# A change to a kernel

A Trainium2 kernel in Tile. Each change is traced through the code before it is run; then its result is given, and at the end why.

## The inputs

From the reference program:

~~~python
D_MODEL = 1024
BATCH = 1
SEQ = 512
DEPTH = 2
GLA_HEADS = 4
GLA_DK = 64
GLA_DV = 128
GLA_RANK = 16
GLA_TAU = 16.0
GLA_CHUNK = 64
DIFF_HEADS = 4
DIFF_DH = 64
DIFF_DV = 2 * DIFF_DH
Q_BLOCK = 128
A_QK = GLA_HEADS * GLA_DK
A_V = GLA_HEADS * GLA_DV
B_QK = DIFF_HEADS * 2 * DIFF_DH
B_V = DIFF_HEADS * DIFF_DV
EVEN_IN = 2 * A_QK + 2 * A_V + GLA_RANK + 2 * B_QK + B_V
EVEN_MIX = A_V + B_V
DIL_PATTERNS = ((128, 1), (512, 4), (2048, 16))
DIL_GROUPS = 3
DIL_HEADS = 4
DIL_DH = 128
ODD_IN = DIL_GROUPS * 3 * DIL_HEADS * DIL_DH
ODD_MIX = DIL_HEADS * DIL_DH
D_FF = 2816
CONV_W = 3
EPS = 1e-6
N_EVEN = (DEPTH + 1) // 2
N_ODD = DEPTH // 2
kernel_name = "hybrid_gla_diffattn_dilated_convffn"
_drawn_inputs = setup_inputs
def setup_inputs(seed: int = 0) -> dict:
    key = jax.random.key(seed)
    ks = iter(jax.random.split(key, 32))
    nrm = lambda shape, scale: jax.random.normal(next(ks), shape, jnp.float32) * scale
    gain = lambda shape: 1.0 + nrm(shape, 0.02)
    return {
        "x": nrm((BATCH, SEQ, D_MODEL), 1.0),
        "norm_mix": gain((DEPTH, D_MODEL)),
        "norm_ffn": gain((DEPTH, D_MODEL)),
        "ev_w_in": nrm((N_EVEN, D_MODEL, EVEN_IN), D_MODEL ** -0.5),
        "ev_w_a2": nrm((N_EVEN, GLA_RANK, A_QK), GLA_RANK ** -0.5),
        "ev_b_a": nrm((N_EVEN, A_QK), 0.1),
        "ev_gla_gain": gain((N_EVEN, GLA_DV)),
        "ev_dq_gain": gain((N_EVEN, DIFF_DH)),
        "ev_dk_gain": gain((N_EVEN, DIFF_DH)),
        "ev_lq1": nrm((N_EVEN, DIFF_DH), 0.1),
        "ev_lk1": nrm((N_EVEN, DIFF_DH), 0.1),
        "ev_lq2": nrm((N_EVEN, DIFF_DH), 0.1),
        "ev_lk2": nrm((N_EVEN, DIFF_DH), 0.1),
        "ev_diff_gain": gain((N_EVEN, DIFF_DV)),
        "ev_w_out": nrm((N_EVEN, EVEN_MIX, D_MODEL), EVEN_MIX ** -0.5),
        "od_w_in": nrm((N_ODD, D_MODEL, ODD_IN), D_MODEL ** -0.5),
        "od_q_gain": gain((N_ODD, DIL_DH)),
        "od_k_gain": gain((N_ODD, DIL_DH)),
        "od_w_out": nrm((N_ODD, ODD_MIX, D_MODEL), ODD_MIX ** -0.5),
        "ffn_w_up": nrm((DEPTH, D_MODEL, 2 * D_FF), D_MODEL ** -0.5),
        "ffn_conv_w": nrm((DEPTH, CONV_W, 1, 2 * D_FF), CONV_W ** -0.5),
        "ffn_conv_b": nrm((DEPTH, 2 * D_FF), 0.01),
        "ffn_w_down": nrm((DEPTH, D_FF, D_MODEL), D_FF ** -0.5),
    }
def setup_inputs(seed=0):
    import zlib
    import numpy as np
    out = dict(_drawn_inputs(seed))
    spreads = {}
    factors = {'norm_ffn': 3.058,
     'ev_b_a': 3.018,
     'ev_gla_gain': 6.433,
     'ev_dq_gain': 4.656,
     'ev_dk_gain': 5.064,
     'ev_lq1': 6.298,
     'ev_lk1': 8.0,
     'ev_diff_gain': 4.884,
     'od_q_gain': 8.0,
     'od_k_gain': 8.0,
     'ffn_conv_b': 6.316,
     'ev_lq2': 8.0,
     'ev_lk2': 8.0}
    for name, (base, spread) in spreads.items():
        noise = np.random.default_rng([zlib.crc32(name.encode()), seed]).standard_normal(out[name].shape)
        drawn = base * np.exp(spread * noise) if base else spread * noise
        out[name] = __import__('jax').numpy.asarray(drawn.astype(out[name].dtype))
    for name, factor in factors.items():
        out[name] = (out[name] * factor).astype(out[name].dtype)
    return out
~~~

## The kernel

This version passes the check below.

~~~python
import heapq
from contextlib import ExitStack
import numpy as np
import concourse.bass as bass
import concourse.tile as tile
from concourse import mybir
from concourse._compat import with_exitstack
F32 = mybir.dt.float32
F32R = mybir.dt.float32r
I32 = mybir.dt.int32
AF = mybir.ActivationFunctionType
ALU = mybir.AluOpType
AX = mybir.AxisListType
PSUM = bass.MemoryType.PSUM
P = 128
S = 512
D = 1024
DC = D // P
NT = S // P
DFF = 2816
NF = DFF // P
EPS = 1e-6
NEG = -1e30
C_ID, C_LT, C_SM = 0, P, 2 * P
C_KEEP = C_SM + 8
C_E0, C_E1, C_B, C_SU, C_W0, C_W1, C_W2, C_MC, C_MB, C_MC2, C_MD = (C_KEEP + i * P for i in range(11))
C_N = C_MD + P
def constants():
    i = np.arange(P)
    col, row = i[None, :], i[:, None]
    same = (row // 64) == (col // 64)
    c = np.zeros((P, C_N), np.float32)
    c[:, C_ID:C_ID + P] = np.eye(P)
    c[:, C_E0:C_E0 + P] = np.where((col < 64) & (row <= col), -1 / 16, 0)
    c[:, C_E1:C_E1 + P] = np.where(col < 64, np.where((row > col) & (row < 64), 1 / 16, 0),
                                   np.where((row >= 64) & (row <= col), -1 / 16, 0))
    c[:, C_B:C_B + P] = np.where(same & (row <= col), 1 / 16, 0)
    c[:, C_SU:C_SU + P] = np.where(row > col, 1 / 16, 0)
    c[:, C_MC:C_MC + P] = np.where(col > row, NEG, 0)
    trow, tcol = (4 * (v % 32) + v // 32 for v in (row, col))
    c[:, C_MC2:C_MC2 + P] = np.where(tcol > trow, NEG, 0)
    c[:, C_MB:C_MB + P] = np.where(tcol < trow, NEG, 0)
    c[:, C_MD:C_MD + P] = np.where((row % 4 == col % 4) & (col <= row), 0, NEG)
    c[:, C_LT:C_LT + P] = np.where(row <= col, 1, 0)
    c[:, C_SM + 0] = 1 / 16
    c[:, C_SM + 1] = np.where(i < 64, 1 / 16, 0)
    c[:, C_SM + 2] = np.where(i < 64, 1, 0)
    c[:, C_SM + 3] = np.where(i < 64, 0.125, 0)
    c[:, C_SM + 4] = np.where(i < 64, 0, 0.125)
    c[:, C_SM + 5] = 1.0
    c[:, C_SM + 6] = EPS
    return c
GROUPS = ((0, 8), (8, 8), (16, 6))
LEAD = 2
HOME = 64
def weight_slabs():
    slabs = []
    def tok(w, c0, n):
        nk = 2 if n == 512 else 4
        slabs.extend((w, 0, k * P, nk, c0, n) for k in range(0, DC, nk))
    def ffn(i):
        for gi, (f0, n) in enumerate(GROUPS):
            for j in range(f0 + (gi > 0), f0 + n + (gi < 2)):
                slabs.extend(("ffn_w_up", i, 0, DC, half + j * P, P) for half in (0, DFF))
            slabs.extend(("ffn_w_down", i, f0 * P, n, c * P, P) for c in range(DC))
    for c0, n in ((2576, 512), (1552, 512), (2064, 512), (0, 512), (1280, 272), (512, 512), (1024, 256)):
        tok("ev_w_in", c0, n)
    for r0 in (512, 0):
        slabs.extend(("ev_w_out", 0, r0, 4, c0, 256) for c0 in range(0, D, 256))
    ffn(0)
    for g, kind in ((0, 0), (0, 1), (1, 0), (1, 1), (2, 0), (2, 1), (0, 2), (1, 2), (2, 2)):
        tok("od_w_in", g * 1536 + kind * 512, 512)
    slabs.extend(("od_w_out", 0, 0, 4, c0, 256) for c0 in range(0, D, 256))
    ffn(1)
    return slabs
def lay_out(a):
    def cols(v):
        return np.moveaxis(v.reshape(*v.shape[:-1], -1, P), -1, 0).reshape(P, -1)
    two = [np.tile(a[k], 2) for k in ("ev_dq_gain", "ev_dk_gain")]
    one = [a[k] for k in ("ev_gla_gain", "ev_diff_gain", "od_q_gain", "od_k_gain")]
    conv = np.concatenate([a["ffn_conv_w"][:, :, 0], a["ffn_conv_b"][:, None]], axis=1)
    weights = [a[w][i, r0:r0 + nk * P, c0:c0 + n].reshape(nk, P, n).transpose(1, 0, 2).ravel()
               for w, i, r0, nk, c0, n in weight_slabs()]
    return {
        "xT": a["x"][0].T.reshape(DC, P, S),
        "weights": np.concatenate(weights),
        "prm": np.concatenate([cols(v) for v in [a["norm_mix"], a["norm_ffn"]] + one + two] + [cols(conv)], axis=1),
        "lqk": np.stack([a[k] for k in ("ev_lq1", "ev_lk1", "ev_lq2", "ev_lk2")]).reshape(1, 4, 64),
        "wa2": np.concatenate([a["ev_w_a2"][0], a["ev_b_a"].reshape(1, -1)]),
        "consts": constants(),
    }
@with_exitstack
def trunk_kernel(ctx: ExitStack, tc: tile.TileContext, x, weights, params, lqks, w_a2, consts, out):
    nc = tc.nc
    V, A, G, T = nc.vector, nc.scalar, nc.gpsimd, nc.tensor
    per = ctx.enter_context(tc.tile_pool(name="per", bufs=1))
    wp = ctx.enter_context(tc.tile_pool(name="wp", bufs=2))
    sm = ctx.enter_context(tc.tile_pool(name="sm", bufs=4))
    tmp = ctx.enter_context(tc.tile_pool(name="tmp", bufs=2))
    ps = ctx.enter_context(tc.tile_pool(name="ps", bufs=8, space=PSUM))
    dr = ctx.enter_context(tc.tile_pool(name="dr", bufs=1, space=bass.MemoryType.DRAM))
    ctx.enter_context(tc.manual_schedule(engines={T.engine}))
    def bank():
        return ps.tile([P, 512], F32, name="bank")
    LN_EXP = "natural_log_exp_and_others"
    A.preload_act_table_set(LN_EXP)
    cst = per.tile([P, HOME * 5], F32, name="cst")[:, :C_KEEP]
    ident = cst[:, C_ID:C_ID + P]
    ones = cst[:, C_SM + 5:C_SM + 6]
    def con(c0, n=P):
        return cst[:, c0:c0 + n]
    SLAB = 1088
    slabs = []
    off = 0
    for _, _, _, a, _, b in weight_slabs():
        slabs.append((weights[off:off + P * a * b].rearrange("(p n) -> p n", p=P), a, b))
        off += P * a * b
    loaded = []
    def load_next():
        src, a, b = slabs[len(loaded)]
        n = a * b
        raw = wp.tile([P, SLAB], F32, name="raw", bufs=3)
        hi = wp.tile([P, SLAB], F32R, name="hi", bufs=3)
        lo = wp.tile([P, SLAB], F32R, name="lo", bufs=3)
        cut = n if loaded else n // 2
        for c0 in range(0, n, cut):
            c1 = min(n, c0 + cut)
            nc.sync.dma_start(raw[:, c0:c1], src[:, c0:c1])
            r = A.activation(hi[:, c0:c1], raw[:, c0:c1], AF.Copy)
            if not loaded:
                tc.keep_in_program_order(r)
            V.tensor_tensor(out=lo[:, c0:c1], in0=raw[:, c0:c1], in1=hi.bitcast(F32)[:, c0:c1], op=ALU.subtract)
        v = [t[:, :n].rearrange("p (a b) -> p a b", a=a) for t in (hi, lo)]
        loaded.append(v)
    used = [0]
    def slab():
        i = used[0]
        used[0] += 1
        while len(loaded) < min(i + 3, len(slabs)):
            load_next()
        return loaded[i]
    xT = per.tile([P, DC, S], F32, name="xT")
    hhi = per.tile([P, DC, S], F32R, name="hhi")
    hlo = per.tile([P, DC, S], F32R, name="hlo")
    def split(hi, lo, src, gain):
        if gain is None:
            A.activation(hi, src, AF.Copy)
            V.tensor_tensor(out=lo, in0=src, in1=hi.bitcast(F32), op=ALU.subtract)
        else:
            A.activation(hi, src, AF.Copy, scale=gain)
            V.scalar_tensor_tensor(out=lo, in0=src, scalar=gain, in1=hi.bitcast(F32), op0=ALU.mult, op1=ALU.subtract)
    def rsqrt(dst, ss, scale, work=None):
        shape = list(dst.shape)
        a, y, u = work or (sm.tile(shape, F32, name=f"rs_{x}{shape[1]}") for x in "ayu")
        V.tensor_scalar(a, ss, scale, EPS, ALU.mult, ALU.add)
        A.activation(y, a, AF.Ln)
        A.activation(y, y, AF.Exp, scale=-0.5)
        V.tensor_tensor(out=u, in0=y, in1=y, op=ALU.mult)
        V.scalar_tensor_tensor(out=u, in0=u, scalar=-0.5, in1=a, op0=ALU.mult, op1=ALU.mult)
        V.scalar_tensor_tensor(out=dst, in0=u, scalar=1.5, in1=y, op0=ALU.add, op1=ALU.mult)
    def to_h(c, gain):
        split(hhi[:, c], hlo[:, c], xT[:, c], gain[:, c:c + 1])
    sqacc = [None]
    def sumsq(c, first):
        if first:
            sqacc[0] = per.tile([P, S], F32, name="sqacc", tag="row", bufs=1)
            tc.keep_in_program_order(A.activation(sqacc[0], xT[:, c], AF.Square))
        else:
            sq = tmp.tile([P, S], F32, name="sq")
            A.activation(sq, xT[:, c], AF.Square)
            V.tensor_tensor(out=sqacc[0], in0=sqacc[0], in1=sq, op=ALU.add)
    class Rstd:
        def __init__(self):
            self.r, self.pb, self.i = None, None, 0
        def add(self, views):
            if self.i == 0:
                self.pb = bank()
            for v in views:
                T.matmul(self.pb[:, self.i:self.i + 1], v, ones, start=(self.i == 0), stop=(self.i == NT - 1))
                self.i += 1
            if self.i == NT:
                self.r = per.tile([P, NT], F32, name="rstd4", bufs=2)
                rsqrt(self.r, self.pb[:, :NT], 1.0 / D)
    def rstd_rows():
        pb = bank()
        T.matmul(pb, ones.to_broadcast([P, P]), sqacc[0], start=True, stop=True)
        bc = per.tile([P, S], F32, name="rstd_bc", tag="row", bufs=1)
        a, y, u = (tmp.tile([P, S], F32, name="qn", bufs=3) for _ in range(3))
        rsqrt(bc, pb, 1.0 / D, (a, y, u))
        return bc
    prm = per.tile([P, 38], F32, name="prm")
    gmix = [prm[:, 8 * i:8 * i + 8] for i in range(2)]
    gffn = [prm[:, 16 + 8 * i:24 + 8 * i] for i in range(2)]
    g_gla = prm[:, 32:33]
    g_diff = prm[:, 33:34]
    g_odd = prm[:, 34:35]
    g_dqk = prm[:, 36:37]
    conv = per.tile([P, 2, 4, 2 * NF], F32, name="conv")
    lam = per.tile([P, 40], F32, name="lam")[:, 0:1]
    def masked(out, sc, mask, nm):
        V.tensor_tensor_reduce(out=out, in0=sc, in1=mask, scale=-1.0, scalar=3e38, op0=ALU.add, op1=ALU.min,
                               accum_out=nm)
    now = [0.0]
    events = []
    count = [0]
    def at(delay, fn, tag):
        count[0] += 1
        heapq.heappush(events, (now[0] + delay, count[0], tag, fn))
    def fire():
        while events and events[0][0] <= now[0]:
            heapq.heappop(events)[3]()
    def pe(us):
        now[0] += us
    def run(steps):
        for us in steps:
            pe(us)
            fire()
    def drain(tag):
        while any(e[2] == tag for e in events):
            e = heapq.heappop(events)
            now[0] = max(now[0], e[0])
            e[3]()
    PASS = 0.216 / 512
    def tok_gemm(n, lhs, evict, before=None):
        ps = [bank() for _ in range(NT)]
        nsl = 4 if n == 512 else 2
        kper = DC // nsl
        for s in range(nsl):
            whi, wlo = slab()
            if before is not None:
                before(s)
            for t in range(NT):
                for k in range(kper):
                    kc = s * kper + k
                    for j, (a, b) in enumerate(((hhi, whi), (hlo, whi), (hhi, wlo))):
                        T.matmul(ps[t][:, :n], lhs(a[:, kc], t), b[:, k, :n],
                                 start=(kc == 0 and j == 0), stop=(kc == DC - 1 and j == 2))
                if s == nsl - 1:
                    evict(t, ps[t])
                yield 3 * kper * n * PASS
    def nat(v, t):
        return v[:, t * P:(t + 1) * P]
    def feat_gemm(nk, ncol, rhi, rlo, evict):
        whi, wlo = slab()
        for d in range(ncol // P):
            ps = bank()
            for k in range(nk):
                for j, (w, r) in enumerate(((whi, rhi), (wlo, rhi), (whi, rlo))):
                    T.matmul(ps, w[:, k, d * P:(d + 1) * P], r(k), start=(k == 0 and j == 0),
                             stop=(k == nk - 1 and j == 2))
            evict(d, ps)
            yield 3 * nk * 512 * PASS
    def add_x(d, ps):
        V.tensor_tensor(out=xT[:, d], in0=xT[:, d], in1=ps, op=ALU.add)
    def heads(v, n=4):
        return v.rearrange("p (h d) -> p h d", h=n)
    def norm_scale(src, nh, r=None):
        sq = tmp.tile([P, S], F32, name="sq")
        if r is None:
            V.tensor_tensor(out=sq, in0=src, in1=src, op=ALU.mult)
        else:
            A.activation(sq, src, AF.Square, scale=r)
        ss = sm.tile([P, nh], F32, name=f"ss{nh}")
        V.tensor_reduce(out=ss, in_=heads(sq, nh), axis=AX.X, op=ALU.add)
        rr = sm.tile([P, nh], F32, name=f"rr{nh}")
        rsqrt(rr, ss, nh / 512)
        if r is not None:
            V.tensor_scalar(rr, rr, r, None, ALU.mult)
        return rr
    def transposes(src):
        pt = bank()
        for h in range(4):
            T.transpose(pt[:, h * P:(h + 1) * P], src[:, h * P:(h + 1) * P], ident)
        pe(0.43)
        return heads(pt)
    def qk_evict(dst, gain, nh, r, tag, then=None, put=None):
        def f(t, ps):
            rr = norm_scale(ps, nh, r(t))
            qn = tmp.tile([P, S], F32, name="qn", bufs=3)
            V.tensor_tensor(out=heads(qn, nh), in0=heads(ps, nh),
                            in1=rr.unsqueeze(2).to_broadcast([P, nh, 512 // nh]), op=ALU.mult)
            def tr():
                pt = transposes(qn)
                to = dst[:, :, t * P:(t + 1) * P]
                if put is not None:
                    to, pt = put(dst, t), pt.rearrange("p h (t l) -> p h t l", t=NT)
                if gain is None:
                    A.activation(to, pt, AF.Copy)
                else:
                    A.activation(to, pt, AF.Copy, scale=gain)
                if then is not None:
                    then(t)
            at(6.5 + t, tr, tag)
        return f
    def scaled(dst, r, c0=0, n=512, then=None):
        def f(t, ps):
            A.activation(dst[:, t, c0:c0 + n], ps[:, :n], AF.Copy, scale=r(t))
            if then is not None:
                then(t)
        return f
    rs4 = Rstd()
    def r0(t):
        return rs4.r[:, t:t + 1]
    with tc.tile_pool(name="m0", bufs=1) as m0, tc.tile_pool(name="t0", bufs=2) as t0:
        def t8(name, dt=F32):
            return m0.tile([P, 4, 512], dt, name=name, tag="t8", bufs=8)
        def t2(shape, name):
            return t0.tile(shape, F32, name=name, tag="t2", bufs=9)
        wide = m0.tile([P, 4 * P], F32, name="wide")
        tri = m0.tile([P, 4, P], F32R, name="tri")
        lqk, tr4 = t2([P, 4, 64], "lqk"), t2([P, 4, P], "tr4")
        def load_params():
            L = nc.sync
            L.dma_start(cst, consts[:, :C_KEEP])
            L.dma_start(tr4, consts[:, C_E0:C_W0].rearrange("p (a b) -> p a b", a=4))
            L.dma_start(wide, consts[:, C_W0:C_MC + P])
            L.dma_start(lqk, lqks.to_broadcast([P, 4, 64]))
            L.dma_start(conv.rearrange("p i q c -> p (i q c)"), params[:, 38:])
        def prepare_params():
            V.tensor_scalar(prm[:, 34:35], prm[:, 34:35], prm[:, 35:36], float(P) ** -0.5, ALU.mult, ALU.mult)
            V.tensor_scalar(prm[:, 36:37], prm[:, 36:37], prm[:, 37:38], 0.125, ALU.mult, ALU.mult)
            V.tensor_scalar(prm[:, 33:34], prm[:, 33:34], 1.0 - (0.8 - 0.6), None, ALU.mult)
            V.tensor_copy(tri, tr4)
            lp = t2([P, 2, 64], "lp")
            le = t2([P, 2], "le")
            lv = lqk.rearrange("p (m q) d -> p m q d", q=2)
            V.tensor_tensor(out=lp, in0=lv[:, :, 0], in1=lv[:, :, 1], op=ALU.mult)
            V.tensor_reduce(out=le, in_=lp, axis=AX.X, op=ALU.add)
            A.activation(le, le, AF.Exp)
            V.tensor_scalar(lam, le[:, 0:1], le[:, 1:2], 0.8 - 0.6, ALU.subtract, ALU.add)
        nc.sync.dma_start(prm, params[:, :38])
        for i in range(4):
            for c in (2 * i, 2 * i + 1):
                nc.sync.dma_start(xT[:, c], x[c])
                if i == 0:
                    to_h(c, gmix[0])
                    if c == 0:
                        load_next()
            if i in (1, 2):
                load_next()
        def before(s):
            if s < 3:
                for c in (2 * s + 2, 2 * s + 3):
                    to_h(c, gmix[0])
            for c in range(max(0, 2 * s - 2), 2 * s if s < 3 else DC):
                sumsq(c, c == 0)
            if s == 2:
                load_params()
                at(6.0, prepare_params, "params")
            if s == 3:
                at(2.0, lambda: rs4.add([nat(sqacc[0], t) for t in range(NT)]), "params")
        bv, qT, kT, aqk, ag, ohi, olo, av = (t8("bv"), t8("qT"), t8("kT"), t8("aqk"), t8("ag"), t8("ohi", F32R),
                                             t8("olo", F32R), t8("av"))
        wa2 = m0.tile([32, 256], F32, name="wa2")
        V.memset(wa2, 0.0)
        G.dma_start(wa2[0:17], w_a2)
        ar = m0.tile([P, NT, 32], F32, name="ar")
        V.memset(ar, 0.0)
        V.memset(ar[:, :, 16:17], 1.0)
        def head_norm(src, n, dst_hi, dst_lo, gain, gate, tag):
            rr = norm_scale(src, 4)
            if gate is not None:
                V.tensor_tensor(out=src, in0=src, in1=gate, op=ALU.mult)
            on = tmp.tile([P, S], F32, name="qn", bufs=3)
            V.tensor_tensor(out=heads(on), in0=heads(src), in1=rr.unsqueeze(2).to_broadcast([P, 4, P]), op=ALU.mult)
            def tr():
                split(dst_hi[:, :, n * P:(n + 1) * P], dst_lo[:, :, n * P:(n + 1) * P], transposes(on), gain)
            at(7.5, tr, tag)
        FILL = 1.2
        SLOPE = 0.55
        DTR = 5.5
        DPV = 2.5
        def diff_scores(i):
            n, h = divmod(i, 4)
            nk = (n + 1) * P
            pr, zs = [], []
            for m in range(2):
                sc = bank()
                rs = slice(64 * m, 64 * m + 64)
                T.matmul(sc[:, :nk], qT[rs, h, n * P:(n + 1) * P], kT[rs, h, :nk], start=True, stop=True)
                pe(4 * nk * PASS)
                nm = sm.tile([P, 16], F32, name="nm")[:, 0:1]
                p = t2([P, 512], f"p{m}")
                masked(p[:, :nk], sc[:, :nk], wide[:, 4 * P - nk:], nm)
                z = sm.tile([P, 1], F32, name=f"z{m}")
                A.activation(p[:, :nk], p[:, :nk], AF.Exp, bias=nm, scale=-1.0, accum_out=z)
                V.reciprocal(z, z)
                pr.append(p)
                zs.append(z)
            V.tensor_scalar(zs[1], zs[1], lam, None, ALU.mult)
            V.tensor_scalar(pr[1][:, :nk], pr[1][:, :nk], zs[1], None, ALU.mult)
            V.scalar_tensor_tensor(out=pr[0][:, :nk], in0=pr[0][:, :nk], scalar=zs[0], in1=pr[1][:, :nk],
                                   op0=ALU.mult, op1=ALU.subtract)
            at(DTR, lambda: diff_tr(n, h, pr[0]), "diff")
            if i < 15:
                at(FILL + SLOPE * (n + 1), lambda: diff_scores(i + 1), "diff")
        def diff_tr(n, h, w):
            nk = (n + 1) * P
            pt = bank()
            for j in range(n + 1):
                T.transpose(pt[:, j * P:(j + 1) * P], w[:, j * P:(j + 1) * P], ident)
            pe(0.107 * (n + 1))
            wT = t2([P, 512], "wT")
            A.activation(wT[:, :nk], pt[:, :nk], AF.Copy)
            at(DPV, lambda: diff_pv(n, h, wT), "diff")
        po = {}
        def diff_pv(n, h, wT):
            if h == 0:
                po[n] = bank()
            for j in range(n + 1):
                T.matmul(po[n][:, h * P:(h + 1) * P], wT[:, j * P:(j + 1) * P], bv[:, j, h * P:(h + 1) * P],
                         start=(h == 0 and j == 0), stop=(h == 3 and j == n))
            pe(0.218 * (n + 1))
            if h == 3:
                o = t0.tile([P, 512], F32, name="o")
                A.activation(o, po[n], AF.Copy)
                head_norm(o, n, ohi, olo, g_diff, None, "diff")
                if n == NT - 1:
                    at(0.5, lambda: gla_sums(0), "gla")
        def after_k(t):
            if t == NT - 1:
                at(1.0, lambda: diff_scores(0), "diff")
        la = m0.tile([P, NT, 2, 256], F32R, name="la")
        dd = m0.tile([P, NT, 8], F32, name="dd")
        St = m0.tile([P, 4, P], F32, name="St")
        Ss = m0.tile([P, 4, P], F32, name="Ss")
        scl = m0.tile([P, 4], F32, name="scl")
        V.memset(scl, 1.0)
        ltm = con(C_LT).bitcast(I32)[:, None, :].to_broadcast([P, 4, P])
        def agr_evict(t, ps):
            A.activation(ar[:, t, 0:16], ps[:, 256:272], AF.Copy, scale=r0(t))
            scaled(ag, r0, 256, 256)(t, ps)
            at(1.0, lambda: decay1(t), "gla")
        def decay1(t):
            pt = bank()
            T.transpose(pt[:32, :P], ar[:, t], ident)
            pe(0.1)
            arT = t0.tile([32, P], F32, name="arT", bufs=1)
            V.tensor_copy(arT, pt[:32, :P])
            at(2.0, lambda: decay2(t, arT), "gla")
        def decay2(t, arT):
            py = bank()
            T.matmul(py[:, :256], arT, wa2, start=True, stop=True)
            pe(0.43)
            ye = t2([P, 2, 256], "ye")
            y, e = ye[:, 0], ye[:, 1]
            A.activation(y, py[:, :256], AF.Copy)
            V.scalar_tensor_tensor(out=e, in0=y, scalar=-1.0, in1=y, op0=ALU.mult, op1=ALU.min)
            A.activation(e, e, AF.Exp)
            A.activation(e, e, AF.Ln, bias=1.0)
            y2 = t2([P, 4, 2, 64], "y2")
            for u in range(2):
                V.scalar_tensor_tensor(out=y2[:, :, u], in0=heads(y), scalar=0.0, in1=heads(e), op0=ALU.min,
                                       op1=ALU.subtract)
            split(heads(la[:, t, 0]), heads(la[:, t, 1]), y2[:, :, 0], None)
            at(4.0, lambda: decay3(t, y2), "gla")
        def decay3(t, y2):
            pd = bank()
            for h in range(4):
                T.matmul(pd[:, 2 * h:2 * h + 2], y2[:, h], con(C_SM, 2), start=(h == 0), stop=(h == 3))
            pe(0.3)
            A.activation(dd[:, t], pd[:, :8], AF.Exp)
        GTICK = 6.0
        def gla_sums(n):
            pe_, pb = bank(), bank()
            for b, q0 in ((pe_, 0), (pb, 2)):
                for u in range(2):
                    for m in range(2):
                        T.matmul(b[:, u * 256:u * 256 + 256], tri[:, q0 + u], la[:, n, m], start=(u == 0 and m == 0),
                                 stop=(u == 1 and m == 1))
            pe(0.87)
            ee = t2([P, 2, 4, 64], "ee")
            eb = t2([P, 2, 4, 64], "eb")
            A.activation(ee.rearrange("p a h d -> p (a h d)"), pe_, AF.Exp)
            A.activation(eb.rearrange("p a h d -> p (a h d)"), pb, AF.Exp)
            q = heads(aqk[:, n, 0:256])
            k = heads(aqk[:, n, 256:512])
            ks = t2([P, 4, 2, 64], "ks")
            qs = t2([P, 4, 2, 64], "qs")
            V.scalar_tensor_tensor(out=ks[:, :, 0], in0=ee[:, 0], scalar=con(C_SM + 2, 1), in1=k, op0=ALU.mult,
                                   op1=ALU.mult)
            V.tensor_tensor(out=ks[:, :, 1], in0=ee[:, 1], in1=k, op=ALU.mult)
            for u in range(2):
                V.scalar_tensor_tensor(out=qs[:, :, u], in0=eb[:, 0], scalar=con(C_SM + 3 + u, 1), in1=q,
                                       op0=ALU.mult, op1=ALU.mult)
            kd = None
            if n < NT - 1:
                kd = t2([P, 4, 2, 64], "kd")
                for u in range(2):
                    V.tensor_tensor(out=kd[:, :, u], in0=eb[:, 1], in1=k, op=ALU.mult)
            at(5.0, lambda: gla_tr(n, ks, qs, kd), "gla")
            if n < NT - 1:
                at(GTICK, lambda: gla_sums(n + 1), "gla")
        def gla_tr(n, ks, qs, kd):
            ksT = t2([P, 4, P], "ksT")
            qsT = t2([P, 4, P], "qsT")
            A.activation(ksT, transposes(ks.rearrange("p h a d -> p (h a d)")), AF.Copy)
            V.tensor_copy(qsT, transposes(qs.rearrange("p h a d -> p (h a d)")))
            at(3.0, lambda: gla_att(n, ksT, qsT, kd), "gla")
        def gla_att(n, ksT, qsT, kd):
            pa = bank()
            for h in range(4):
                T.matmul(pa[:, h * P:(h + 1) * P], ksT[:, h], qsT[:, h], start=(h == 0), stop=(h == 3))
            pe(0.87)
            att = t2([P, 4, P], "att")
            G.memset(att, 0.0)
            V.copy_predicated(out=att, mask=ltm, data=heads(pa))
            when_landed(lambda: gla_out(n, att, qsT, kd))
        landed = []
        waiting = []
        def when_landed(fn):
            if len(landed) == 2:
                at(3.0, fn, "gla")
            else:
                waiting.append(fn)
        def landing(t):
            if t == NT - 1:
                landed.append(1)
                if len(landed) == 2:
                    for i, fn in enumerate(waiting):
                        at(1.0 + 3 * i, fn, "gla")
        def gla_out(n, att, qsT, kd):
            po = bank()
            for h in range(4):
                hs = slice(h * P, (h + 1) * P)
                T.matmul(po[:, hs], att[:, h], av[:, n, hs], start=(h == 0), stop=(h == 3 and n == 0))
                if n > 0:
                    T.matmul(po[:, hs], qsT[:, h], Ss[:, h], start=False, stop=(h == 3))
            pe(0.87 if n == 0 else 1.75)
            o = t0.tile([P, 512], F32, name="o")
            A.activation(o, po, AF.Copy)
            if n < NT - 1:
                V.tensor_copy(scl[64:128, :], dd[64:128, n + 1].rearrange("p (h u) -> p h u", u=2)[:, :, 1])
                pv = bank()
                for h in range(4):
                    hs = slice(h * P, (h + 1) * P)
                    T.matmul(pv[:, hs], kd[:, h], av[:, n, hs], start=(h == 0), stop=(h == 3))
                pe(1.6)
                pvv = heads(pv)
                if n == 0:
                    V.tensor_copy(St, pvv)
                else:
                    for h in range(4):
                        V.scalar_tensor_tensor(out=St[:, h], in0=St[:, h], scalar=dd[:, n, 2 * h:2 * h + 1],
                                               in1=pvv[:, h], op0=ALU.mult, op1=ALU.add)
                for h in range(4):
                    V.tensor_scalar(Ss[:, h], St[:, h], scl[:, h:h + 1], None, ALU.mult)
            head_norm(o, n, oahi, oalo, g_gla, ag[:, n], "gla")
        def agr1_evict(t, ps):
            scaled(ag, r0, 0, 256)(t, ps)
            if t == NT - 1:
                A.activation(ag.rearrange("p t d -> p (t d)"), ag.rearrange("p t d -> p (t d)"), AF.Silu)
                tc.keep_in_program_order(A.preload_act_table_set(LN_EXP))
            landing(t)
        def late(t, ps):
            at(8.0, lambda: scaled(bv, r0)(t, ps), "params")
        run(tok_gemm(512, nat, late, before))
        run(tok_gemm(512, nat, qk_evict(qT, g_dqk, 8, r0, "diff")))
        run(tok_gemm(512, nat, qk_evict(kT, None, 8, r0, "diff", after_k)))
        run(tok_gemm(512, nat, scaled(aqk, r0)))
        run(tok_gemm(272, nat, agr_evict))
        oahi, oalo = t8("oahi", F32R), t8("oalo", F32R)
        run(tok_gemm(512, nat, scaled(av, r0, then=landing)))
        run(tok_gemm(256, nat, agr1_evict))
        for half, (hi, lo) in enumerate(((ohi, olo), (oahi, oalo))):
            drain(("diff", "gla")[half])
            for c0 in range(0, DC, 2):
                def ev(d, ps, c0=c0, half=half):
                    add_x(c0 + d, ps)
                    if half == 1:
                        to_h(c0 + d, gffn[0])
                        sumsq(c0 + d, c0 + d == 0)
                run(feat_gemm(4, 256, lambda k: hi[:, k], lambda k: lo[:, k], ev))
    def ffn(i, done):
        with tc.tile_pool(name=f"f{i}", bufs=2) as fp:
            def up(j):
                whi, wlo = slab()
                ps = bank()
                for kc in range(DC):
                    for m, (w, r) in enumerate(((whi, hhi), (wlo, hhi), (whi, hlo))):
                        T.matmul(ps, w[:, kc], r[:, kc], start=(kc == 0 and m == 0),
                                 stop=(kc == DC - 1 and m == 2))
                pe(3 * DC * 512 * PASS)
                return ps
            def conv3(ps, j, name):
                u = fp.tile([P, S], F32, name="u" + name)
                c = fp.tile([P, S], F32, name="c" + name)
                V.tensor_tensor(out=u, in0=ps, in1=bc, op=ALU.mult)
                cw = [conv[:, i, q, j:j + 1] for q in range(4)]
                A.activation(c, u, AF.Identity, bias=cw[3], scale=cw[2])
                V.scalar_tensor_tensor(out=c[:, 1:], in0=u[:, :S - 1], scalar=cw[1], in1=c[:, 1:], op0=ALU.mult,
                                       op1=ALU.add)
                V.scalar_tensor_tensor(out=c[:, 2:], in0=u[:, :S - 2], scalar=cw[0], in1=c[:, 2:], op0=ALU.mult,
                                       op1=ALU.add)
                return c
            ghi, glo = {}, {}
            def gate(j, pg, pv):
                cg = conv3(pg, j, "g")
                cv = conv3(pv, NF + j, "v")
                silu = A.activation(cg, cg, AF.Silu)
                if j == NF - 1:
                    tc.keep_in_program_order(A.preload_act_table_set(LN_EXP))
                V.tensor_tensor(out=cv, in0=cg, in1=cv, op=ALU.mult)
                ghi[j] = fp.tile([P, S], F32R, name="ghi", bufs=10)
                glo[j] = fp.tile([P, S], F32R, name="glo", bufs=10)
                split(ghi[j], glo[j], cv, None)
            def chunk(j):
                pg = up(j)
                gate(j, pg, up(NF + j))
                fire()
            def down(gi):
                f0, n = GROUPS[gi]
                last = gi == len(GROUPS) - 1
                def part(c, w, ps, ks, ts=slice(0, S)):
                    for k in ks:
                        for m, (a, b) in enumerate(((w[0], ghi), (w[1], ghi), (w[0], glo))):
                            T.matmul(ps[:, ts], a[:, k], b[f0 + k][:, ts], start=(k == 0 and m == 0),
                                     stop=(k == n - 1 and m == 2))
                    pe(3 * len(ks) * (ts.stop - ts.start) * PASS)
                def end(c, ps, ts=slice(0, S)):
                    V.tensor_tensor(out=xT[:, c, ts], in0=xT[:, c, ts], in1=ps[:, ts], op=ALU.add)
                    if last:
                        done(c, ts)
                first = min(LEAD, DC) if last else 0
                pend = []
                for c in range(first):
                    w, ps = slab(), bank()
                    part(c, w, ps, range(n - 1))
                    pend.append((c, w, ps))
                for c, w, ps in pend:
                    part(c, w, ps, (n - 1,))
                    end(c, ps)
                for c in range(first, DC):
                    w = slab()
                    parts = 2 if last and i == 1 and c == DC - 1 else 1
                    for q in range(parts):
                        ps, ts = bank(), slice(q * S // parts, (q + 1) * S // parts)
                        part(c, w, ps, range(n), ts)
                        fire()
                        end(c, ps, ts)
            p0 = up(0), up(NF)
            bc = rstd_rows()
            p1 = up(1), up(NF + 1)
            gate(0, *p0)
            gate(1, *p1)
            for gi, (f0, n) in enumerate(GROUPS):
                for j in range(f0 + (1 if gi else 2), f0 + n + (gi < 2)):
                    chunk(j)
                down(gi)
    def by_res(v):
        return v.rearrange("p (l r) -> p r l", r=4)
    def done0(c, ts):
        hi, lo = (v[:, c].rearrange("p (r l) -> p r l", r=4) for v in (hhi, hlo))
        split(hi, lo, by_res(xT[:, c]), gmix[1][:, c:c + 1])
        sumsq(c, c == 0)
    ffn(0, done0)
    rs1s = Rstd()
    def make_rs(s):
        if s in (1, 2):
            rs1s.add([by_res(sqacc[0])[:, t] for t in (2 * s - 2, 2 * s - 1)])
    def rs1(t):
        return rs1s.r[:, t:t + 1]
    with tc.tile_pool(name="m1", bufs=1) as m1:
        def t8(name, dt=F32):
            return m1.tile([P, 4, 512], dt, name=name, tag="t8", bufs=4)
        st0 = m1.tile([P, HOME], F32, name="st0")[:, :8 * NT].rearrange("p (t a h) -> p t a h", t=NT, a=2)
        st12 = m1.tile([P, NT, 2, 2, 4], F32, name="st12")
        st = [st0, st12[:, :, 0], st12[:, :, 1]]
        masks = m1.tile([P, 4, P], F32, name="masks")
        nc.sync.dma_start(masks, consts[:, C_MC:].rearrange("p (a b) -> p a b", a=4))
        PR = [m1.tile([P, 4, 7, P], F32, name="PR0")] + [m1.tile([P, 4, NT, P], F32, name=f"PR{g}") for g in (1, 2)]
        vts = [m1.tile([P, NT, 512], F32, name=f"vt{g}") for g in range(3)]
        fac = []
        weighed = set()
        def probs(dst, sc, g, t, h):
            nk = sc.shape[1]
            m = masks[:, 3 - nk // P:3].rearrange("p a b -> p (a b)") if g == 0 else masks[:, 3 * (g - 1)]
            nm = st[g][:, t, 0, h:h + 1]
            masked(dst, sc, m, nm)
            A.activation(dst, dst, AF.Exp, bias=nm, scale=-1.0, accum_out=st[g][:, t, 1, h:h + 1])
        def scores(g, t, q, k):
            ts = slice(t * P, (t + 1) * P)
            if g == 0:
                nk = P if t == 0 else 2 * P
                for hp in range(2):
                    sc = bank()
                    for h in range(2):
                        o = h * 256
                        T.matmul(sc[:, o:o + nk], q[:, 2 * hp + h, ts], k[:, 2 * hp + h, (t + 1) * P - nk:(t + 1) * P],
                                 start=(h == 0), stop=(h == 1))
                    pe(8 * nk * PASS)
                    for h in range(2):
                        b0 = max(0, 2 * t - 1)
                        dst = PR[0][:, 2 * hp + h, b0:b0 + nk // P].rearrange("p b k -> p (b k)")
                        probs(dst, sc[:, h * 256:h * 256 + nk], 0, t, 2 * hp + h)
            else:
                sc = bank()
                for h in range(4):
                    hs = slice(h * P, (h + 1) * P)
                    T.matmul(sc[:, hs], q[:, h, ts], k[:, h, ts], start=(h == 0), stop=(h == 3))
                pe(0.87)
                for h in range(4):
                    probs(PR[g][:, h, t], sc[:, h * P:(h + 1) * P], g, t, h)
            if t < NT - 1:
                at(5.0, lambda: scores(g, t + 1, q, k), "scores")
            elif g == 0:
                residues()
            elif g == 2:
                factors()
        s0 = m1.tile([P, HOME], F32, name="s0")[:, :8 * NT].rearrange("p (t a h) -> p t a h", t=NT, a=2)
        f0 = m1.tile([P, HOME], F32, name="f0")[:, :NT * 4].rearrange("p (t h) -> p t h", t=NT)
        d0 = dr.tile([P, NT, 8], F32, name="d0")
        e0 = dr.tile([P, NT, 4], F32, name="e0")
        def residues():
            G.dma_start(d0, st0.rearrange("p t a h -> p t (a h)"))
            for t in range(NT):
                G.dma_start(s0[32 * t:32 * t + 32].rearrange("p r a h -> p r (a h)"),
                            d0.rearrange("(r l) t c -> t l r c", r=4)[t])
        def factors():
            sn = [s0, st[1], st[2]]
            mx = m1.tile([P, NT, 4], F32, name="mx")
            V.tensor_tensor(out=mx, in0=sn[0][:, :, 0], in1=sn[1][:, :, 0], op=ALU.min)
            V.tensor_tensor(out=mx, in0=mx, in1=sn[2][:, :, 0], op=ALU.min)
            eg = m1.tile([P, 3, NT, 4], F32, name="eg")
            for g in range(3):
                V.tensor_tensor(out=eg[:, g], in0=mx, in1=sn[g][:, :, 0], op=ALU.subtract)
            A.activation(eg.rearrange("p g t h -> p (g t h)"), eg.rearrange("p g t h -> p (g t h)"), AF.Exp)
            den = m1.tile([P, NT, 4], F32, name="den")
            dt = m1.tile([P, NT, 4], F32, name="dt")
            V.tensor_tensor(out=den, in0=eg[:, 0], in1=sn[0][:, :, 1], op=ALU.mult)
            for g in (1, 2):
                V.tensor_tensor(out=dt, in0=eg[:, g], in1=sn[g][:, :, 1], op=ALU.mult)
                V.tensor_tensor(out=den, in0=den, in1=dt, op=ALU.add)
            V.reciprocal(den, den)
            for g in range(3):
                V.tensor_tensor(out=eg[:, g], in0=eg[:, g], in1=den, op=ALU.mult)
            G.dma_start(e0, eg[:, 0])
            for r in range(4):
                G.dma_start(f0[32 * r:32 * r + 32], e0.rearrange("(t l) r h -> r l t h", t=NT)[r])
            fac.extend((f0, eg[:, 1], eg[:, 2]))
            for i in range(12):
                at(10.0 + 3.5 * i, lambda i=i: weigh(i // 4, i % 4), "weigh")
        def weigh(g, h):
            nb = 7 if g == 0 else 4
            for b in range(nb):
                t = (b + 1) // 2 if g == 0 else b
                V.tensor_scalar(PR[g][:, h, b], PR[g][:, h, b], fac[g][:, t, h:h + 1], None, ALU.mult)
            def tr():
                for b0 in range(0, nb, 4):
                    n = min(4, nb - b0)
                    pt = bank()
                    for b in range(n):
                        T.transpose(pt[:, b * P:(b + 1) * P], PR[g][:, h, b0 + b], ident)
                    pe(0.107 * n)
                    A.activation(PR[g][:, h, b0:b0 + n].rearrange("p b k -> p (b k)"), pt[:, :n * P], AF.Copy)
                weighed.add((g, h))
            at(1.5, tr, "weigh")
        def pv(groups, h):
            po = bank()
            blocks = [(g, b) for g in groups for b in range(7 if g == 0 else 4)]
            for i, (g, b) in enumerate(blocks):
                t, kb = ((b + 1) // 2, b // 2) if g == 0 else (b, b)
                T.matmul(po[:, t * P:(t + 1) * P], vts[g][:, kb, h * P:(h + 1) * P], PR[g][:, h, b], start=(i == 0),
                         stop=(i == len(blocks) - 1))
            pe(0.218 * len(blocks))
            return po
        def pv0(h):
            if (0, h) not in weighed:
                at(2.0, lambda: pv0(h), "pv")
                return
            po = pv((0,), h)
            A.activation(oacc[:, h].rearrange("p (r t l) -> p t r l", r=4, t=NT),
                         po.rearrange("p (t r l) -> p t r l", t=NT, r=4), AF.Copy)
        def after_k(g, q, k):
            def f(t):
                if t == NT - 1:
                    at(2.5 if g == 0 else 1.0, lambda: scores(g, 0, q, k), "scores")
            return f
        def by_tile(dst, r):
            return dst.rearrange("p h (t r l) -> p r h t l", t=NT, r=4)[:, r]
        def values0(r, ps):
            vs = m1.tile([P, 512], F32, name="vs", bufs=2)
            A.activation(vs, ps, AF.Copy, scale=rs1(r))
            for t in range(NT):
                G.dma_start(vts[0][32 * r:32 * r + 32, t], vs[32 * t:32 * t + 32])
        for g in range(3):
            q, k = t8("q"), t8("k")
            put = by_tile if g == 0 else None
            run(tok_gemm(512, nat, qk_evict(q, g_odd, 4, rs1, "scores", put=put), make_rs if g == 0 else None))
            run(tok_gemm(512, nat, qk_evict(k, None, 4, rs1, "scores", after_k(g, q, k), put)))
        oacc = m1.tile([P, 4, S], F32, name="oacc")
        for g in range(3):
            if g == 2:
                drain("scores")
                for h in range(4):
                    at(3.0 + 4 * h, lambda h=h: pv0(h), "pv")
            run(tok_gemm(512, nat, values0 if g == 0 else scaled(vts[g], rs1)))
        drain("weigh")
        drain("pv")
        o1hi, o1lo = t8("o1hi", F32R), t8("o1lo", F32R)
        for h in range(4):
            po = pv((1, 2), h)
            V.tensor_tensor(out=oacc[:, h], in0=oacc[:, h], in1=po, op=ALU.add)
            hi, lo = (v[:, h].rearrange("p (l r) -> p l r", r=4) for v in (o1hi, o1lo))
            split(hi, lo, oacc[:, h].rearrange("p (r l) -> p l r", r=4), None)
        for c0 in range(0, DC, 2):
            def ev1(d, ps, c0=c0):
                add_x(c0 + d, ps)
                to_h(c0 + d, gffn[1])
                sumsq(c0 + d, c0 + d == 0)
            run(feat_gemm(4, 256, lambda k: o1hi[:, k], lambda k: o1lo[:, k], ev1))
    def done1(c, ts):
        A.dma_start(out[c, :, ts], xT[:, c, ts])
    ffn(1, done1)
def kernel(**inputs):
    import concourse.bacc as _bacc
    from concourse.bass_utils import run_bass_kernel_spmd as _run
    nc = _bacc.Bacc("TRN2", target_bir_lowering=False, num_devices=1)
    arrays, args = {}, []
    for name, a in lay_out(inputs).items():
        a = np.ascontiguousarray(a)
        arrays[f"in_{name}_dram"] = a
        args.append(nc.dram_tensor(f"in_{name}_dram", a.shape, mybir.dt.from_np(a.dtype), kind="ExternalInput").ap())
    args.append(nc.dram_tensor("out_0_dram", (DC, P, S), F32, kind="ExternalOutput").ap())
    with tile.TileContext(nc) as tc:
        trunk_kernel(tc, *args)
    r = _run(nc, [arrays], core_ids=[0])
    yT = r.results[0]["out_0_dram"].reshape(D, S)
    return np.ascontiguousarray(yT.T)[None]
~~~

## The check

Each version is built for the chip and then run in the instruction-level simulator with its race detector on. The run must end, and the outputs must be finite and agree with the reference within bounds. A version can fail by a data race, a semaphore race, a deadlock, NaN or inf, wrong values, a read of memory that it has not written, or a refusal by the build. The simulator fills memory that was never written with NaN and refuses most reads of bytes that still belong to an earlier tile. Tile gives a tile its slot at its first write; tiles of one tag take their slots in the order in which the code first writes them, while other ready work may be reordered; a deadlock over slots is found when the kernel is built.

## Change 1, to the kernel above

~~~diff
--- before.py
+++ after.py
@@ -351,9 +351,10 @@
                 at(2.0, lambda: rs4.add([nat(sqacc[0], t) for t in range(NT)]), "params")
         bv, qT, kT, aqk, ag, ohi, olo, av = (t8("bv"), t8("qT"), t8("kT"), t8("aqk"), t8("ag"), t8("ohi", F32R),
                                              t8("olo", F32R), t8("av"))
-        wa2 = m0.tile([32, 256], F32, name="wa2")
+        wa2 = m0.tile([P, 256], F32, name="wa2")
         V.memset(wa2, 0.0)
-        G.dma_start(wa2[0:17], w_a2)
+        for t in range(NT):
+            G.dma_start(wa2[32 * t:32 * t + 17], w_a2)
         ar = m0.tile([P, NT, 32], F32, name="ar")
         V.memset(ar, 0.0)
         V.memset(ar[:, :, 16:17], 1.0)
@@ -430,21 +431,28 @@
         def agr_evict(t, ps):
             A.activation(ar[:, t, 0:16], ps[:, 256:272], AF.Copy, scale=r0(t))
             scaled(ag, r0, 256, 256)(t, ps)
-            at(1.0, lambda: decay1(t), "gla")
-        def decay1(t):
+            if t == NT - 1:
+                at(1.5, decay1, "gla")
+        def decay1():
             pt = bank()
-            T.transpose(pt[:32, :P], ar[:, t], ident)
+            T.transpose(pt[:, :P], ar.rearrange("p t c -> p (t c)"), ident)
             pe(0.1)
-            arT = t0.tile([32, P], F32, name="arT", bufs=1)
-            V.tensor_copy(arT, pt[:32, :P])
-            at(2.0, lambda: decay2(t, arT), "gla")
-        def decay2(t, arT):
-            py = bank()
-            T.matmul(py[:, :256], arT, wa2, start=True, stop=True)
-            pe(0.43)
+            arT = t0.tile([P, P], F32, name="arT", bufs=1)
+            V.tensor_copy(arT, pt[:, :P])
+            at(2.5, lambda: decay2(arT), "gla")
+        def decay2(arT):
+            py = [bank() for _ in range(2)]
+            for t in (0, 2, 1, 3):
+                rs = slice(32 * t, 32 * t + 32)
+                T.matmul(py[t // 2][:, t % 2 * 256:t % 2 * 256 + 256], arT[rs], wa2[rs], start=(t % 2 == 0),
+                         stop=(t % 2 == 1))
+            pe(0.6)
+            for t in range(NT):
+                at(3.0 * t, lambda t=t: decay_y(t, py[t // 2][:, t % 2 * 256:t % 2 * 256 + 256]), "gla")
+        def decay_y(t, py):
             ye = t2([P, 2, 256], "ye")
             y, e = ye[:, 0], ye[:, 1]
-            A.activation(y, py[:, :256], AF.Copy)
+            A.activation(y, py, AF.Copy)
             V.scalar_tensor_tensor(out=e, in0=y, scalar=-1.0, in1=y, op0=ALU.mult, op1=ALU.min)
             A.activation(e, e, AF.Exp)
             A.activation(e, e, AF.Ln, bias=1.0)
@@ -453,7 +461,7 @@
                 V.scalar_tensor_tensor(out=y2[:, :, u], in0=heads(y), scalar=0.0, in1=heads(e), op0=ALU.min,
                                        op1=ALU.subtract)
             split(heads(la[:, t, 0]), heads(la[:, t, 1]), y2[:, :, 0], None)
-            at(4.0, lambda: decay3(t, y2), "gla")
+            at(6.0, lambda: decay3(t, y2), "gla")
         def decay3(t, y2):
             pd = bank()
             for h in range(4):
~~~

### Trace

**Step 1. The hunks.**
- Hunk 1: `wa2` grows from [32, 256] to [128, 256] fp32 in pool `m0`. Four GpSimd DMAs write `w_a2` (17 rows) to partitions 0–16, 32–48, 64–80 and 96–112.
- Hunk 2, `agr_evict` and `decay1`: `decay1` is queued once, at t = 3. One transpose takes all of `ar` as [128, 128] into `pt[:, :P]`. `arT` becomes [128, 128], pool `t0`, bufs=1.
- Hunk 2, `decay2`: two PSUM tiles `py[0]` and `py[1]` of tag `bank`. Four matmuls in the order t = 0, 2, 1, 3 use operands `arT[rs]`, `wa2[rs]` on 32 partitions from 32t.
- Hunk 2, `decay_y`: new name for the old tail of `decay2`, queued at 0, 3, 6, 9. It reads a 256-column half of a bank and writes `la[:, t]` and `y2` (tag `t2`).
- Hunk 3: the delay of `decay3` goes from 4.0 to 6.0. It writes `dd[:, t]`.

**Step 2. `wa2`.** Is every partition that is read also written? `V.memset(wa2, 0.0)` covers all 128 partitions, and the four DMAs overwrite disjoint ranges after it as tracked writes. Each 32-row group holds 16 weight rows, the bias row and 15 zero rows. The bytes per partition stay 1024, so no space is added.

**Step 3. The single transpose.** `ar` is [128, 4, 32], so the flat column index is 32t + c. After the transpose, partition 32t + c of `arT` holds channel c of token tile t, which lines up with `wa2[32t:32t+32]`. The two memsets fill all of `ar`. `agr_evict` writes columns 0:16 for t = 0..3 before `decay1` is queued at t = 3. `arT` is still 512 bytes per partition. The layout is consistent.

**Step 4. The four matmuls by hand.**

| Order | t | Operand partitions | Output | start | stop |
|---|---|---|---|---|---|
| 1 | 0 | 0–31 | `py[0][:, 0:256]` | True | False |
| 2 | 2 | 64–95 | `py[1][:, 0:256]` | True | False |
| 3 | 1 | 32–63 | `py[0][:, 256:512]` | False | True |
| 4 | 3 | 96–127 | `py[1][:, 256:512]` | False | True |

Are the operands legal? The Trainium skill, TensorE: Matmul & The Clock Gate, says the row position of a tile is the start partition of its SBUF operands and may be 0, 32, 64 or 96. Both operands of each matmul start at the same partition, so all four positions are allowed.

Do the flags give right sums? Each output spans 128 partitions, so the `start=True` matmul clears the written-bits of the whole bank on all four quadrants. The second matmul finds columns 256:512 clear and overwrites them. Taken one at a time, the values are `arT[rs].T @ wa2[rs]`, as before.

**Step 5. Two row tiles in one bank.** Is anything ordering matmul 1 against matmul 3? Both write bank `py[0]`, on all four quadrants, from row tiles 0 and 32. Matmuls 2 and 4 do the same on `py[1]` from row tiles 64 and 96. The TensorE page cited above says that matmuls in distinct row groups run concurrently, starting about 4 ns apart. One matmul of another row group between them therefore does not separate 1 from 3: each streams 256 fp32 columns, far longer than 8 ns.

The Trainium skill, PSUM — Partial Sum Buffer, states that different row tiles cannot access one bank at the same time and that software must synchronise them. It reports the collision error as measured for two such writes into one bank and quadrant at four or more fp32 columns. Matmuls start and end in program order, but that order does not prevent overlap.

The code places no wait between them. All four depend on `V.tensor_copy(arT, pt[:, :P])` and the writes of `wa2`, and nothing makes one of the four wait for another. Tile gives two TensorE instructions queue order only, so it puts no wait between them. The passing `diff_scores` also uses two row tiles, rows 0–63 and 64–127, but calls `sc = bank()` inside the `m` loop, one bank for each row tile. The old `decay2` had one matmul per bank. The new loop is the first place where two row tiles share a bank: an unordered pair of PSUM writes, present on every schedule because TensorE is under `manual_schedule`.

**Step 6. Trace order of `la` against its reader.** Is `la[:, n]` written in the code before `gla_sums(n)` reads it? Times are on the `now` clock, and events fire only after a yield.
- `diff_scores(0)` is due near 9.2 after the last eviction of the k gemm (6.5 + 3 + 1.0 from that eviction is 10.5, and the gemm ends 1.3 after it).
- The chain of 16 scores has nominal gaps 4·1.75 + 4·2.3 + 4·2.85 + 3·3.4 = 37.8, plus at least the score matmul time, about 15. The tail adds 5.5 + 2.5 + 0.5 and more. `gla_sums(0)` thus comes no earlier than about 72 after that eviction.
- The `aqk` gemm costs 16·1.296 = 20.7 and the 272-column gemm 8·1.377 = 11. The eviction at t = 3 falls near 1.3 + 20.7 + 11 = 33, plus the diff work charged by `pe` in between, roughly 10 to 15.
- `decay_y(0)` follows about 4.7 later and `decay_y(3)` 9 after that, so between about 50 and 65 with firing granularity.
- `gla_sums(3)` comes three ticks of 6.0 after `gla_sums(0)`.

Each writer precedes its reader by a clear margin, on an estimate rather than an exact replay.

**Step 7. `dd` and slots.** `decay3(t)` is due 6 after `decay_y(t)`, so the last is near 70. `gla_out` waits for both landings, which need the `av` gemm (20.7) and the 256-column gemm (10.4) after the time of 45 or so. `dd` is written first. The two `py` banks now live about 9 units beside four gemm banks, `po[n]` and short-lived score banks, out of 8 slots. `y2` lives longer among the 9 `t2` slots. A slot deadlock at build is possible, but the exact event interleaving cannot be formed by hand, and no cycle shows in the printed lines: `decay_y` reads `py` on ScalarE without needing a further bank.

**Step 8. Reads of `py`.** `A.activation(y, py, AF.Copy)` reads a half bank on ScalarE. Tile serialises same-bank pairs of two engines within a tile, so this read follows both matmuls of the bank.

**Step 9. Weighing.** The layout, the flags and the trace order hold. The certain fault is step 5: row tiles 0 and 32 write `py[0]`, and row tiles 64 and 96 write `py[1]`, with no wait. A slot deadlock from step 7 would be met earlier but is only possible. A refusal by the builder of this bank sharing, or of the tile at partition 96, is not established by the printed lines. The forecast is failure by a PSUM bank conflict between TensorE writes in `decay2`.

Verdict before the run: it fails with a data race (chance of passing: 17 in 100).

### Result

The version failed with a data race.

~~~text
PsumBankConflict: PSUM bank conflict (core 0): PE WRITE(bank_1333) and the earlier PE WRITE(bank_1333) both use PSUM bank 0, partitions 0-31, and nothing orders them: the earlier instruction is PE instruction #581 and engine PE is only synchronized with PE instructions through #563. PSUM collision: two Tensor Engine matmuls from different row tiles (stationary operands at SBUF partitions 0 and 32, tiling mode 32x128) write the same PSUM bank quadrant (partitions 0-127 and 0-127) without ordering. The PE array runs different row tiles of one tiling mode concurrently; on trn2 this is NRT error 1004 (PSUM_COLLISION) at 4 or more fp32 columns per matmul and silently wrong sums at 1-2 columns.
Prior Instruction I-1335 :  PE Matmult wait:S[DVE_49]>=183 out=[dt.float32@bank_1333_set:[[512, 128], [1, 256]]] in=[dt.float32@wa2_134_set:[[256, 32], [1, 256]], dt.float32@arT_1281_set:[[128, 32], [1, 128]]] start_tensor_calc=True stop_tensor_calc=False tile_size=(32, 128) tile_position=(0, 0)  update:S[PE_49]++1
Current Instruction I-1337 :  PE Matmult wait:S[DMASW1_49]>=16 out=[dt.float32@bank_1333_set+256:[[512, 128], [1, 256]]] in=[dt.float32@wa2_134_set+8192:[[256, 32], [1, 256]], dt.float32@arT_1281_set+4096:[[128, 32], [1, 128]]] start_tensor_calc=False stop_tensor_calc=True tile_size=(32, 128) tile_position=(32, 0)  update:S[PE_49]++1
~~~

## Trying a fix

Step 5 found it. Instructions I-1335 and I-1337 are the `decay2` matmuls for t = 0 and t = 1, `tile_position` (0, 0) and (32, 0), both writing `bank_1333`, which is `py[0]`. The matmuls for t = 2 and 3 repeat the slip in `py[1]`. Each row tile needs its own bank; issuing them in pairs keeps two banks.

~~~diff
--- before.py
+++ after.py
@@ -440,14 +440,16 @@
             arT = t0.tile([P, P], F32, name="arT", bufs=1)
             V.tensor_copy(arT, pt[:, :P])
-            at(2.5, lambda: decay2(arT), "gla")
-        def decay2(arT):
+            at(2.5, lambda: decay2(arT, 0), "gla")
+        def decay2(arT, t0_):
             py = [bank() for _ in range(2)]
-            for t in (0, 2, 1, 3):
+            for i in range(2):
+                t = t0_ + i
                 rs = slice(32 * t, 32 * t + 32)
-                T.matmul(py[t // 2][:, t % 2 * 256:t % 2 * 256 + 256], arT[rs], wa2[rs], start=(t % 2 == 0),
-                         stop=(t % 2 == 1))
-            pe(0.6)
-            for t in range(NT):
-                at(3.0 * t, lambda t=t: decay_y(t, py[t // 2][:, t % 2 * 256:t % 2 * 256 + 256]), "gla")
+                T.matmul(py[i][:, :256], arT[rs], wa2[rs], start=True, stop=True)
+            pe(0.3)
+            for i in range(2):
+                at(3.0 * i, lambda i=i: decay_y(t0_ + i, py[i][:, :256]), "gla")
+            if t0_ == 0:
+                at(6.0, lambda: decay2(arT, 2), "gla")
         def decay_y(t, py):
             ye = t2([P, 2, 256], "ye")
~~~

Every row tile now writes a bank of its own, and a bank's next writer waits for its ScalarE reader, so no two row tiles meet unordered. At most two `py` tiles are held at once, as before, and for a shorter time, which avoids four banks waiting beside four gemm banks and `po[n]`. The single transpose stays. The event order shifts slightly, so a slot deadlock over `t2` or `bank` remains possible but unlikely. Chance of passing: 86 in 100.

The patched version passed the check.

The run confirms that giving each row tile its own bank cures the fault, the pair in `py[1]` included, and that the new order builds without a slot deadlock; the patched version was not run on a chip. It gives up only the chance that all four row tiles run together: the matmuls now go out in pairs. No printed place needs the same mending, since `diff_scores` already calls `bank()` once per row tile.

## Why change 1 failed

The deciding rule stands in the message and in the Trainium skill, PSUM — Partial Sum Buffer: different row tiles of one tiling mode may not write one bank quadrant without synchronisation. Before the change the one matmul of `decay2` used partitions 0-31 and had a bank to itself, so no second row tile could meet it. A run on a chip would fail too: at 256 fp32 columns both sources give error 1004.

The trace in hindsight. Step 5 decided it, with the row-tile rule. Step 6 is false in "due near 9.2 after the last eviction": from the eviction it is at least 6.5 + 3 + 1.0 = 10.5, and 9.2 counts from the end of the gemm. Step 6 also counts one step too many in "1.3 + 20.7 + 11 = 33": `evict(t, ps[t])` runs before the last `yield`, so the sum is 1.3 + 20.7 + 7·1.377 = 31.6. Its "events fire only after a yield" is false as well: `drain` fires events without one. Step 7 is false in giving both `py` banks about 9 units: `py[0]` is last read by `decay_y(1)`, due at 3, and only `py[1]` lasts to 9. Steps 6 and 7 rested on estimated event times, not a replay.

The first result settles two doubts. The build found no slot deadlock (step 7), and it accepted both the shared bank and the tile at partition 96 (step 9). The trace order of `la` and `dd` with the failing version's timing was not run to the end; the patched version passed with its second pair of matmuls in a later event.

To carry over. When small-K matmuls are batched with operands starting at different SBUF partitions (0, 32, 64, 96), list the PSUM tile that each row tile writes. Two row tiles that write one bank quadrant with no wait between them can collide even at disjoint columns, and interleaving the issue order does not separate them.
